# A change to a kernel

A Trainium2 kernel in Tile. Each change is traced through the code before it is run; then its result is given, and at the end why.

## The inputs

From the reference program:

~~~python
D_MODEL = 1024
BATCH = 1
SEQ = 2048
DEPTH = 1
DEC_BATCH = 1
DEC_SEQ = 512
PAST_LEN = 128
GRID_W = 64
D_MIX = D_MODEL
N_MIXERS = 4
GROUP_W = D_MIX // N_MIXERS
HEAD_DIM = 64
GROUP_HEADS = GROUP_W // HEAD_DIM
EPS = 1e-6
SGU_CHUNK = 128
DN_HEADS = GROUP_HEADS
DN_DK = HEAD_DIM
DN_DV = HEAD_DIM
DN_CHUNK = 64
CONV_K = 5
DN_CONV_CH = DN_HEADS * (2 * DN_DK + DN_DV)
ATT_HEADS = GROUP_HEADS
ATT_KV_HEADS = 2
ATT_QBLOCK = 128
ROPE_THETA = 10000.0
ROPE_AXIS_DIM = HEAD_DIM // 2
ROPE_FREQS = ROPE_AXIS_DIM // 2
POOL_WINDOWS = (2, 4, 8, 16)
POOL_GROUP = GROUP_W // len(POOL_WINDOWS)
IN_WIDTHS = (
    GROUP_W, GROUP_W, GROUP_W,
    DN_HEADS * DN_DK, DN_HEADS * DN_DK, DN_HEADS * DN_DV,
    DN_HEADS * DN_DV, 2 * DN_HEADS, 2 * DN_HEADS,
    ATT_HEADS * HEAD_DIM, ATT_KV_HEADS * HEAD_DIM,
    ATT_KV_HEADS * HEAD_DIM, ATT_HEADS * HEAD_DIM,
    GROUP_W, GROUP_W,
)
IN_COLS = sum(IN_WIDTHS)
kernel_name = "hybrid_parallel_group_encoder"
~~~

The reference program's inputs, by name, type and shape:

~~~text
x_prompt: float32 [1, 2048, 1024]
x_sample: float32 [1, 512, 1024]
norm_w: float32 [1, 1024]
w_in: float32 [1, 1024, 3088]
sgu_w: float32 [1, 4, 128, 128]
sgu_b: float32 [1, 4, 128]
conv_w: float32 [1, 5, 768]
a_log: float32 [1, 2, 4]
dt_bias: float32 [1, 2, 4]
dn_norm_w: float32 [1, 64]
q_norm_w: float32 [1, 64]
k_norm_w: float32 [1, 64]
pool_w: float32 [1, 4, 64, 64]
pool_scale: float32 [1, 256]
w_out: float32 [1, 1024, 1024]
~~~

## The kernel

This version passes the check below. Parts that the changes do not touch are left out, as marked.

~~~python
from contextlib import ExitStack
import concourse.bass as bass
import concourse.tile as tile
from concourse import mybir
from concourse._compat import with_exitstack
F32 = mybir.dt.float32
F16 = mybir.dt.float16
I32 = mybir.dt.int32
AF = mybir.ActivationFunctionType
ALU = mybir.AluOpType
AX = mybir.AxisListType
PSUM = bass.MemoryType.PSUM
# ... lines 13 to 20 left out
EARLY = 4
# ... lines 22 to 37 left out
class Trunk:
# ... lines 39 to 44 left out
        self.I, self.O = ins, outs
# ... lines 46 to 48 left out
        self.NB, self.NT = self.T // 512, self.T // 128
        self.seqs = [(0, NP), (NP, NS)]
        self.first = {s // 512 for s, n in self.seqs}
        self.last = {(s + n) // 512 - 1 for s, n in self.seqs}
    def rsqrt_pool(self, pool, y, x, shape, tag):
        G, V = self.nc.gpsimd, self.nc.vector
        t = pool.tile(shape, F32, tag=tag + "_t", name=tag + "_t", bufs=2)
        V.tensor_scalar(y.bitcast(I32), x.bitcast(I32), -0.5, MAGIC, op0=ALU.mult, op1=ALU.add)
        for _ in range(3):
# ... lines 58 to 62 left out
        V = self.nc.vector
        t = pool.tile(shape, F32, tag=tag + "_t", name=tag + "_t", bufs=2)
        V.tensor_scalar(y.bitcast(I32), x.bitcast(I32), -0.5, MAGIC, op0=ALU.mult, op1=ALU.add)
        for _ in range(3):
# ... lines 67 to 70 left out
    def pool(self, ctx, name, bufs=1, side="left"):
        p = ctx.enter_context(self.tc.tile_pool(name=name, bufs=bufs, side=side, reuse_waits="tile"))
        self.pools.append((name, p))
        return p
    def split3(self, parts, x, V=None):
        V = V or self.nc.vector
        for i, p in enumerate(parts):
            V.tensor_copy(p, x)
            if i < 2:
                V.tensor_tensor(x, x, p, op=ALU.subtract)
    def bank(self, tag, shape, name):
# ... lines 82 to 94 stand in the diff
        return self.st.tile([128, 8, 128], F32, tag="wst", name="wst")
    def split_w_sb(self, t, w):
        nc = self.nc
        nc.scalar.activation(t[:, 0], w, AF.Copy, scale=WS)
        nc.vector.scalar_tensor_tensor(t[:, 1], w, WS, t[:, 0], op0=ALU.mult, op1=ALU.subtract)
    def mm_fm(self, ps, w, x):
        *_, last = self.mm_parts(ps, w, x)
        return last
# ... lines 103 to 110 stand in the diff
            for p, v in zip(ps, w):
                for i, (a, b) in enumerate(((0, 0), (1, 0), (0, 1))):
                    mm = self.nc.tensor.matmul(p, v[:, a, k, :], x[k][:, b, :], start=k + i == 0, stop=k == 7 and i == 2)
            if mid and k == MID:
                mid(mm.ins)
        return mm.ins
    def consts(self, ctx):
        tc, nc, I = self.tc, self.nc, self.I
        self.cp = cp = self.pool(ctx, "const")
        self.nw = cp.tile([128, 8], F32, name="nw")
        self.ident = cp.tile([128, 128], F32, name="ident")
        self.ps = ctx.enter_context(tc.tile_pool(name="psum", bufs=1, space=PSUM))
# ... lines 123 to 140 stand in the diff
        self.LCJ = cp.tile([128, NT, 8], F32, name="lcj")
        self.C16 = cp.tile([128, NT, 3, 8], F16, name="c16")
        self.EG = [cp.tile([128, NT, 4], F32, name=f"eg{i}") for i in range(2)]
        self.NEG = [cp.tile([128, NT, 4], F32, name=f"neg{i}") for i in range(2)]
        self.KDS = [cp.tile([128, NT, 4], F32, name=f"kds{i}") for i in range(2)]
        self.EGT = cp.tile([128, NT, 8], F32, name="egt")
        self.RQK = cp.tile([128, NT, 8], F32, name="rqk")
    def load(self, name, shape, src=None, pool=None):
        t = (pool or self.cp).tile(shape, F32, tag=name, name=name)
        self.nc.sync.dma_start(t, self.I[name] if src is None else src)
        return t
    def late_consts(self, p):
        nc, I, cp = self.nc, self.I, self.cp
# ... lines 154 to 163 left out
        self.id16 = cp.tile([128, 128], F16, name="id16")
        nc.vector.tensor_copy(self.id16, self.ident)
        self.dnw = cp.tile([128, 1], F32, name="dnw")
        for i in range(2):
            nc.sync.dma_start(self.dnw[i * 64:i * 64 + 64, :], I["dn_norm_w"].rearrange("(p o) -> p o", o=1))
        self.mc = [load("mcf", [128, 128]), load("mcb", [128, 128])]
        self.sel = cp.tile([24, 8], F16, name="sel")
        nc.gpsimd.dma_start(self.sel, I["sel"])
    def phase1(self):
        tc, nc, I = self.tc, self.nc, self.I
        V, A, G, PE = nc.vector, nc.scalar, nc.gpsimd, nc.tensor
        NB = self.NB
        with ExitStack() as ctx:
            P = lambda n, b: self.pool(ctx, n, b, "right")
            xp, ho, sp, rp = P("x1", 5), P("h1o", 1), P("s1", 2), P("raw", 2)
            wp, he, ep, gp = P("w1", 1), P("h1e", 1), P("e1", 2), P("gt", 1)
            W, C = {}, {}
# ... lines 181 to 189 stand in the diff
                nc.sync.dma_start(sgu, I["sguT"])
                C["b"] = sgb = gp.tile([128, 2, 128], F32, name="sgb")
                for h in range(4):
                    nc.sync.dma_start(sgb[(h % 2) * 64:(h % 2) * 64 + 64, h // 2, :],
                                      I["sgu_b"][h:h + 1, :].to_broadcast([64, 128]))
            raws, sums = {}, {}
            def row_sums(b):
                ss = sums[b] = sp.tile([128, 4], F32, tag="ssx", name="ssx")
                for tt in range(4):
                    t0 = b * 512 + tt * 128
                    xm = sp.tile([128, 1024], F32, tag="xm", name="xm")
                    nc.sync.dma_start(xm, I["x"][t0:t0 + 128, :])
                    A.activation(xm, xm, AF.Square, accum_out=ss[:, tt:tt + 1])
            def load_x(b):
                xt = []
                def load_xt(k):
                    if b == 0 and k > 4:
                        xk = ep.tile([128, 512], F32, tag="cv", name="xt") if k < 7 else \
                            ep.tile([128, 512], F32, tag="sq", name="xt", bufs=1)
                    else:
                        xk = xp.tile([128, 512], F32, tag="xt", name="xt")
# ... lines 211 to 241 left out
                r = sp.tile([128, 4], F32, tag="rx", name="rx")
                self.rsqrt(sp, r, ss, [128, 4], "rx")
                rb = self.bank("D", [128, 512], "rb")
# ... lines 245 to 258 stand in the diff
                raw = raws[b]
                sq_ps = self.bank("C", [128, 4, 4], "ssps")
                vs, keys = [], []
                for ct in range(6):
                    cv = ep.tile([128, 512], F32, tag="cv", name="cv")
                    if CVA:
                        A.activation(cv, raw[:, ct, 0:512], AF.Copy, scale=self.convw[:, ct, 0:1])
                    else:
                        V.tensor_scalar(cv, raw[:, ct, 0:512], self.convw[:, ct, 0:1], None, op0=ALU.mult)
                    for i in range(1, 5):
                        V.scalar_tensor_tensor(cv, raw[:, ct, i:i + 512], self.convw[:, ct, i:i + 1], cv,
                                               op0=ALU.mult, op1=ALU.add)
                    if ct < 4:
                        s, pair = 1 - ct // 2, ct % 2
                        dst = cv if s else ep.tile([128, 512], F32, tag=f"k{pair}", name="k", bufs=1)
                        A.activation(dst, cv, AF.Silu)
                        if not s:
                            keys.append(dst)
                        hl = ep.tile([128, 2, 512], F16, tag="hl", name="hl")
                        A.activation(hl[:, 0], dst, AF.Copy, scale=KSC)
                        V.scalar_tensor_tensor(hl[:, 1], dst, KSC, hl[:, 0], op0=ALU.mult, op1=ALU.subtract)
# ... lines 280 to 286 stand in the diff
                        sq = ep.tile([128, 512], F32, tag="sq", name="sq", bufs=1)
                        A.activation(sq, dst, AF.Square)
                        for tt in range(4):
                            PE.matmul(sq_ps[:, tt, pair:pair + 3:2], sq[:, tt * 128:(tt + 1) * 128],
                                      self.ones2, start=True, stop=True)
                    else:
                        v = ep.tile([128, 512], F32, tag=f"v{ct}", name="v", bufs=1)
                        C["silu"] = A.activation(v, cv, AF.Silu).ins
                        vs.append(v)
                x8 = ep.tile([128, 4, 8], F32, tag="x8", name="x8")
                V.tensor_scalar(x8[:, :, 4:8], sq_ps, EPS, None, op0=ALU.add)
                kv = ep.tile([128, 4, 2, 4, 64], F32, tag="kv", name="kv", bufs=1)
# ... lines 299 to 323 left out
                for tt in range(4):
                    if tt % 2 == 0:
                        tp = turn(tt // 2, vs)
# ... lines 327 to 333 stand in the diff
                for ct in range(6):
                    acc = self.bank("P", [128, 512], "acc")
                    self.mm_fm(acc, get_w(ct), xs)
                    A.activation(raw[:, ct, 2:514], acc, AF.Copy, scale=IWS)
# ... lines 338 to 346 left out
            def tmajor(b, xs):
                w = get_w("tm")
                av = ep.tile([128, 4, 256], F32, tag="av", name="av", bufs=1)
# ... lines 350 to 352 left out
                for tt in range(4):
                    t = b * 4 + tt
                    acc = self.bank("P", [128, 512], "acct")
# ... lines 356 to 362 stand in the diff
                    cv3 = acc[:, 256:384].rearrange("p (k d) -> p k d", k=2)
                    A.activation(vt[:, tt, :, 0:64], cv3, AF.Copy, scale=IWS)
                    V.scalar_tensor_tensor(vt[:, tt, :, 65:129], cv3, IWS, vt[:, tt, :, 0:64],
                                           op0=ALU.mult, op1=ALU.subtract)
                    A.activation(self.BA[:, t, :], acc[:, 384:400], AF.Copy, scale=IWS)
                nc.sync.dma_start(self.VT[b], vt.rearrange("p t k d -> p t (k d)"))
                sq = sp.tile([128, 16, 64], F32, tag="xm", name="sqa")
                A.activation(sq.rearrange("p a d -> p (a d)"), av.rearrange("p a d -> p (a d)"), AF.Square)
# ... lines 371 to 389 left out
            self.BA = gp.tile([128, self.NT, 16], F32, name="ba")
# ... lines 391 to 394 left out
            early = ho.tile([128, 2, 8, 512], F16, tag="xs", name="early").bitcast(F32).rearrange(
                "p a k (j c) -> p (a k j c)", c=128).rearrange("p (n k c) -> p n k c", n=4, k=8)
# ... lines 397 to 403 left out
            for b in range(NB):
                xs = nxt
# ... lines 406 to 410 left out
                av = tmajor(b, xs)
# ... lines 412 to 416 left out
    def gates(self, p):
        tc, nc, I = self.tc, self.nc, self.I
        V, A, G, PE = nc.vector, nc.scalar, nc.gpsimd, nc.tensor
# ... lines 420 to 431 left out
        V.tensor_scalar(b, b, 1.0, None, op0=ALU.add)
# ... lines 433 to 435 left out
        V.tensor_tensor(xa, al, bc(dt), op=ALU.add)
        V.scalar_tensor_tensor(e, xa, -1.0, xa, op0=ALU.mult, op1=ALU.min)
        A.activation(e, e, AF.Exp)
        V.tensor_scalar(u, e, 1.0, None, op0=ALU.add)
        A.activation(l, u, AF.Ln)
        V.scalar_tensor_tensor(u, u, -1.0, e, op0=ALU.add, op1=ALU.subtract)
        V.tensor_tensor(l, l, u, op=ALU.subtract)
        V.scalar_tensor_tensor(l, xa, 0.0, l, op0=ALU.max, op1=ALU.add)
# ... lines 444 to 447 left out
        V.tensor_tensor(rk2, rk, rk, op=ALU.mult)
# ... lines 449 to 473 left out
    SRC = ("bz0", "bz1", "QA", "QB", "C", "D", "cz0", "cz1", "dz0", "dz1", "au0", "au1", "az0", "az1")
    def fold(self):
        nc, I, G, PE, A = self.nc, self.I, self.nc.gpsimd, self.nc.tensor, self.nc.scalar
# ... lines 477 to 484 left out
    def weights(self, *names):
        nc, I, PE, A = self.nc, self.I, self.nc.tensor, self.nc.scalar
        off, src = 0, {}
        for n in self.SRC:
            wd = 64 if n in "CD" else 128
# ... lines 490 to 493 left out
        for n in names:
            self.W2[n] = self.wp.tile([128, 2, 8, 128], F16, tag=f"w2_{self.nw2 % 5}", name="w2")
            self.nw2 += 1
            w = self.stage()
            if n in fold:
                ct, cs, cd = fold[n]
                dxt = self.stage().rearrange("p a b -> p (a b)")
                nc.sync.dma_start(dxt, I["wdxT"][ct * 128:ct * 128 + 128, :])
                m = cs.stop - cs.start
                for kh in range(2):
                    fp = self.bank("F", [128, 4, 128], "foldp")
                    for k in range(4):
                        PE.matmul(fp[:, k, 0:m], dxt[:, (kh * 4 + k) * 128:(kh * 4 + k) * 128 + 128], self.bd[:, ct, cs],
                                  start=True, stop=True)
# ... lines 508 to 514 stand in the diff
        V, A, G, PE = nc.vector, nc.scalar, nc.gpsimd, nc.tensor
        NB, W = self.NB, self.W2
        if "qw" not in vars(self):
            wp = self.wp
            self.qw = qw = wp.tile([128, 4], F32, name="qw")
            nc.sync.dma_start(qw, I["qkw"])
            V.tensor_scalar(qw[:, 0:2], qw[:, 0:2], 0.125 * IWS, None, op0=ALU.mult)
            V.tensor_scalar(qw[0:64, 3:4], qw[0:64, 3:4], -1.0, None, op0=ALU.mult)
            self.pedge = wp.tile([128, 2, 2, 8], F32, name="pedge")
            nc.sync.dma_start(self.pedge, I["pedge"])
            self.pinv = wp.tile([128, 2], F32, name="pinv")
            nc.sync.dma_start(self.pinv, I["pinv"])
            self.rexp, self.blk = [], wp.tile([128, 8], F32, name="blk")
            nc.sync.dma_start(self.blk, I["blk"])
            for h in (4, 2):
                self.rexp.append(wp.tile([3 * h, 128], F16, name=f"rexp{h}"))
# ... lines 531 to 543 left out
        def gate(n, xs, dst, tags, acc=None):
            if acc is None:
                acc = self.bank(tags, [128, 512], "accz")
# ... lines 547 to 599 left out
        def pool_ready(b, f):
# ... lines 601 to 606 left out
                G.tensor_copy(before[:, 520:528], raw[:, 8:16])
                pool_block(b - 1, f)
            if b in self.last:
# ... lines 610 to 623 stand in the diff
            V.tensor_tensor(t[1], c, cs[:, 1], op=ALU.mult)
            V.tensor_tensor(a, a, cs[:, 0], op=ALU.mult)
            V.tensor_tensor(c, c, cs[:, 0], op=ALU.mult)
            V.tensor_tensor(a, a, t[1], op=ALU.subtract)
            V.tensor_tensor(c, c, t[0], op=ALU.add)
        def finish_q(b, q, rt):
# ... lines 630 to 634 left out
            for i in range(2):
                A.activation(s[:, 0, i], q[i], AF.Copy)
                V.tensor_tensor(s[:, 1, i], q[i], s[:, 0, i], op=ALU.subtract)
            store_qk(self.QS[b], s)
        def rope_k(kt, ks, cs):
            V.scalar_tensor_tensor(kt, kt, qw[:, 2:3], cs[:, 0], op0=ALU.mult, op1=ALU.mult)
            V.scalar_tensor_tensor(ks, ks, qw[:, 3:4], cs[:, 1], op0=ALU.mult, op1=ALU.mult)
            G.tensor_tensor(kt, kt, ks, op=ALU.add)
        def finish_k(b, kt, rt):
            s = ep.tile([128, 2, 2, 512], F16, tag="qk16", name="k16", bufs=1)[:, :, 0:1]
            with urgent():
                rb = norm_spread(rt, 2)
# ... lines 647 to 653 stand in the diff
                    late.pop(0)()
        urgent = lambda: tc.high_priority(offset=URG)
# ... lines 656 to 665 stand in the diff
            xs = xs or load_xs(b)
            for n in names:
                if n[0] in "bc":
                    z = tmp512("zz", ZT)
                    yield from gate(n, xs, z, tags)
                    nc.sync.dma_start(self.SZ[b]["bc".index(n[0]) * 2 + int(n[2])], z)
# ... lines 672 to 679 left out
                if n[0] == "a":
                    acc = self.bank(tags, [128, 512], "accu")
# ... lines 682 to 692 left out
        def chain(sq, h, finish):
            st = {}
# ... lines 695 to 701 left out
        for b in range(NB if stop is None else stop):
# ... lines 703 to 706 left out
            xs = load_xs(b)
            tags = tags_of(b)
            lo, hi = slice(0, 64), slice(64, 128)
            def col(n):
                acc = self.bank(tags, [128, 512], "accq")
# ... lines 712 to 716 left out
            if "QA" in names:
                q = [ep.tile([128, 512], F32, tag=f"q{i}", name="q", bufs=1) for i in range(2)]
                sqs = []
                for i, n in enumerate(("QA", "QB")):
                    acc, mm = col(n)
# ... lines 722 to 728 left out
            if "E" in names:
                acc, mm = col("E")
# ... lines 731 to 734 left out
            if "C" in names:
                kt, ks = [ep.tile([128, 512], F32, tag=f"k{i}", name="k", bufs=1) for i in range(2)]
                raw = new_raw(b, 0)
                ac, ad = (self.bank(tags, [128, 512], "accq") for _ in range(2))
                mm = self.mm_fm2((ac, ad), (W["C"], W["D"]), xs, later)
# ... lines 740 to 756 left out
    def phase3(self, kp, ap, wp, ep, e5, rest, post):
        tc, nc, I = self.tc, self.nc, self.I
        V, A, G, PE, NB = nc.vector, nc.scalar, nc.gpsimd, nc.tensor, self.NB
        if True:
# ... lines 761 to 777 left out
            def row_max(seq, b, h):
                s0, n, KA, KB, vt = seq
# ... lines 780 to 782 left out
                mm = ap.tile([128, 4, nsc], F32, tag="mm", name="mm")
# ... lines 784 to 798 left out
            def attn(seq, b, h, nxt):
                s0, n, KA, KB, vt = seq
                nst, kv = n // 128, h // 2
# ... lines 802 to 805 left out
                O = self.bank("O", [128, 4, 65], "O")
                for st in range(nst):
# ... lines 808 to 818 left out
                    for qt in range(4):
                        q = slice(qt * 128, qt * 128 + 128)
                        for i, (w, a, z) in enumerate(((0, 0, 65), (0, 65, 129), (1, 0, 65))):
                            mm = PE.matmul(O[:, qt, 0:z - a], p[:, w, q], v[:, a:z], start=st == 0 and qt == 0 and i == 0,
# ... lines 823 to 840 left out
            def outproj(b):
# ... lines 842 to 847 left out
                def units():
                    for tt in range(4):
# ... lines 850 to 865 left out
                        dst = self.O[0][t0:t0 + 128, :] if t0 < self.NP else self.O[1][t0 - self.NP:t0 - self.NP + 128, :]
# ... lines 867 to 883 left out
            def load_kv(s0, n):
                KA, KB = [], []
                vt = kp.tile([128, n // 512, 4, 2, 130], F16, tag=f"vt{s0}", name="vt3")
                for b in range(n // 512):
                    nc.sync.dma_start(vt[:, b].rearrange("p t k d -> p t (k d)"), self.VT[s0 // 512 + b])
                for kv in range(2):
# ... lines 890 to 901 stand in the diff
            work = []
            for s0, n in self.seqs:
                if True:
                    seq = load_kv(s0, n)
                work += [(seq, b, h) for b in range(s0 // 512, (s0 + n) // 512) for h in range(4)]
            with tc.high_priority(offset=2000000):
                for _ in row_max(*work[0]):
# ... lines 909 to 919 left out
    def run(self):
        tc = self.tc
        self.ropeng = tc.nc.gpsimd
        with ExitStack() as ctx:
            self.consts(ctx)
            self.st = self.pool(ctx, "wst", 2, "right")
            with ExitStack() as c1:
# ... lines 927 to 929 left out
                with ExitStack() as c2:
# ... lines 931 to 942 left out
                    wp = self.pool(c1, "wo")
# ... lines 944 to 954 left out
                self.phase3(kp, ap, wp, e3, lambda: self.pool(c1, "e5"), rest(), lambda b: post(po, b))
    def front(self, dp, dq):
        nc = self.nc
        V, A, G, PE = nc.vector, nc.scalar, nc.gpsimd, nc.tensor
        TTs = [dp.tile([128, 8, 128], F32, name=f"tt{d}") for d in range(2)]
        Tns = [dp.tile([128, 8, 64], F32, name=f"tn{d}") for d in range(2)]
        for x in TTs + Tns:
            G.memset(x, 0.0)
        done, st = [], {}
        def pre(t):
# ... lines 965 to 980 stand in the diff
                PE.matmul(gp, self.id16, self.neg[d].unsqueeze(1).to_broadcast([128, 4, 128]), start=True, stop=False,
                          skip_group_check=True)
                dt = dq.tile([128, 4, 128], F32, tag="dt", name="dt", bufs=3)
                for u in range(4):
                    PE.matmul(gp[:, u, :], self.sel[:, d * 4 + u:d * 4 + u + 1].to_broadcast([24, 128]), ct,
# ... lines 986 to 988 left out
                dts.append(dt)
            for d in range(2):
                nls.append(dp.tile([128, 4, 128], F32, tag="nl", name="nl", bufs=8 + 2 * EARLY))
            for par in range(2):
                kk = self.bank(grp, [128, 2, 2, 128], "kk")
                for pr in range(2):
                    for x in (kx, ky):
                        PE.matmul(kk[:, pr].rearrange("p s f -> p (s f)"), kx[:, par * 2 + pr, 0, :],
                                  x[:, par * 2 + pr].rearrange("p s f -> p (s f)"), start=x is kx, stop=x is ky)
                us = slice(par * 2, par * 2 + 2)
                for d in range(2):
                    V.scalar_tensor_tensor(nls[d][:, us, :], kk[:, :, 0, :], -1.0 / KSC ** 2, dts[d][:, us, :],
# ... lines 1001 to 1021 stand in the diff
            b = tds[0][0] // 4
            done.append(b)
            nf = dp.tile([128, 1056], F32, tag="lnl", name="lnl", bufs=1)
            xf = dp.tile([128, 1056], F32, tag="lx", name="lx", bufs=1)
# ... lines 1026 to 1028 left out
            nl, xt, nh, xh = sq(nf), sq(xf), halves(nf), halves(xf)
            nc.sync.dma_start(nf[:, 0:1024], self.DG[b])
            G.memset(xf, 0.0)
            G.memset(xf[:, 0:1024:33], 1.0)
            def dot(out, x, y, shape):
# ... lines 1034 to 1040 left out
            z = xt[:, 0:16, 16:32]
            for k in range(0, 16, 4):
                dot(z[:, k:k + 4, :], nl[:, 16:32, k:16].unsqueeze(1), xt[:, k:k + 4, k:16].unsqueeze(2), [128, 4, 16, 16 - k])
            for k in range(12, -4, -4):
                w = xt[:, 16:20 + k, 16 + k:20 + k].rearrange("p b a -> p a b")
                dot(z[:, :, k:k + 4], w.unsqueeze(1), z[:, :, 0:k + 4].unsqueeze(2), [128, 16, 4, k + 4])
            nc.sync.dma_start(self.XL[b], xf[:, 0:1024])
        def levels(t):
            nls = [[st.pop((t + j, d)) for j in range(2)] for d in range(2)]
# ... lines 1050 to 1062 stand in the diff
                    for B in range(4):
                        r = slice(B * 32, B * 32 + 32)
                        A.activation(TT[r, :, r], d32[r], AF.Copy)
                else:
                    tnd = d32
                    for B in range(4):
                        r = slice(B * 32, B * 32 + 32)
                        V.transpose(TT[r, :, r], d32[r])
                for j in range(2):
                    B = 2 * d + j
                    r = slice(B * 32, B * 32 + 32)
                    A.activation(Tn[r, :, j * 32:j * 32 + 32], tnd[r], AF.Copy)
# ... lines 1075 to 1097 left out
            for d, H, pr, sr in halves:
                if H == d:
                    c0 = pr.start - d * 64
# ... lines 1101 to 1104 left out
            z2p = self.bank("CE", [128, 8, 64], "z2p")
            z2 = dp.tile([128, 8, 64], F32, tag="z", name="z2", bufs=2)
            for u in range(8):
                for d, Pr, Sr in ends:
                    PE.matmul(z2p[Sr, u, :], at(d, u, Pr, Sr), Tns[d][Pr, u, :], start=True, stop=True,
                              tile_position=(Pr.start, Sr.start))
            A.activation(z2, z2p, AF.Copy)
            t2p = self.bank("CE", [128, 8, 64], "t2p")
            for u in range(8):
                for d, Pr, Sr in ends:
                    PE.matmul(t2p[Pr, u, :], z2[Sr, u, :], TTs[d][Sr, u, Sr], start=True, stop=True,
                              tile_position=(Sr.start, Pr.start))
# ... lines 1117 to 1127 stand in the diff
        V, A, G, PE = nc.vector, nc.scalar, nc.gpsimd, nc.tensor
        S = {}
# ... lines 1130 to 1143 stand in the diff
                            kds.unsqueeze(3).to_broadcast([128, 4, 2, 64]), op=ALU.mult)
            G.tensor_tensor(kv[:, 0], kv[:, 0], kds.to_broadcast([128, 4, 64]), op=ALU.mult)
            G.tensor_tensor(k16[:, 1], kv[:, 0].unsqueeze(2).to_broadcast([128, 4, 2, 64]), k16[:, 0], op=ALU.subtract)
            s = S.get((seq, d))
            up = self.bank("D", [128, 512], "up")
            ks = up.rearrange("p (q h d) -> p q h d", q=2, h=4)
            o = dp.tile([128, 4, 64], F32, tag="o", name="o", bufs=3)
            PAIRS = ((0, 0), (0, 1), (1, 0))
            each = lambda x: x.unsqueeze(2).to_broadcast([128, 4, 64])
            if s is None:
                S[seq, d] = dp.tile([128, 4, 64], F32, tag=f"S{seq}{d}", name="S", bufs=1)
# ... lines 1155 to 1170 left out
            av, su = ks[:, 0], ks[:, 1]
# ... lines 1172 to 1230 left out
        for q, (s0, n) in enumerate(self.seqs):
# ... lines 1232 to 1269 left out
def host_arrays(np, inp):
    g = {k: np.asarray(v) for k, v in inp.items()}
    xp, xs = g["x_prompt"][0], g["x_sample"][0]
    NP, NS = xp.shape[0], xs.shape[0]
    x = np.concatenate([xp, xs], 0)
    w = g["w_in"][0]
    names = ["au", "av", "az", "bq", "bk", "bv", "bz", "bb", "ba", "cq", "ck", "cv", "cz", "dx", "dz"]
    widths = [256, 256, 256, 256, 256, 256, 256, 8, 8, 256, 128, 128, 256, 256, 256]
    W, o = {}, 0
    for n, wd in zip(names, widths):
        W[n] = w[:, o:o + wd]
# ... lines 1281 to 1288 stand in the diff
    out["sguT"] = g["sgu_w"][0].transpose(2, 0, 1)
    out["sgu_b"] = g["sgu_b"][0]
    out["ident"] = np.eye(128, dtype=np.float32)
    o2 = np.zeros((128, 2), np.float32)
# ... lines 1293 to 1295 left out
    l, i = np.arange(128)[:, None], np.arange(128)[None, :]
    f4 = np.float32
    out["mgf"], out["mgb"] = (l <= i).astype(f4), (l >= i).astype(f4)
    out["mcf"], out["mcb"] = out["mgf"] - (l <= 63).astype(f4), out["mgb"] - (l >= 64).astype(f4)
    out["lgf"], out["lgb"] = (l > i).astype(f4), (l < i).astype(f4)
    out["negf"], out["negb"] = -60000.0 * (l > i).astype(f4), -60000.0 * (l < i).astype(f4)
    out["dt_bias"], out["a_log"] = g["dt_bias"][0].reshape(8), g["a_log"][0].reshape(8)
# ... lines 1303 to 1309 stand in the diff
    wcol = lambda v, part: v[qx(part) % 64]
    k0, k1 = (wcol(kn, i)[:64] for i in range(2))
    out["qkw"] = np.stack([wcol(qn, 0), wcol(qn, 1), np.concatenate([k0, k1]), np.concatenate([k1, k0])], 1)
    win = np.repeat(np.array([2, 4, 8, 16]), 64).reshape(2, 128)
    out["pinv"] = (1.0 / win).T.astype(f4)
    t = np.arange(8)[None, None, :]
    left = win[:, :, None] / (np.minimum(t, win[:, :, None] // 2) + win[:, :, None] // 2)
    right = win[:, :, None] / (np.minimum(8 - t, win[:, :, None] // 2) + win[:, :, None] // 2)
    out["pedge"] = np.stack([left, right], 2).transpose(1, 0, 2, 3).astype(f4)
    blk = np.zeros((128, 8), f4)
# ... lines 1320 to 1349 left out
~~~

## The check

Each version is built for the chip and then run in the instruction-level simulator with its race detector on. The run must end, and the outputs must be finite and agree with the reference within bounds. A version can fail by a data race, a semaphore race, a deadlock, NaN or inf, wrong values, a read of memory that it has not written, or a refusal by the build. The simulator fills memory that was never written with NaN and refuses most reads of bytes that still belong to an earlier tile. Tile gives a tile its slot at its first write; tiles of one tag take their slots in the order in which the code first writes them, while other ready work may be reordered; a deadlock over slots is found when the kernel is built. The race detector takes semaphore waits and drains, with what follows from them, as order. Queue order serves between TensorE's matmuls and transposes, except in the row-tile case below; on another engine it does not order a compute instruction's write after an earlier compute instruction's read, whatever the distance. It also counts as data races, when nothing orders them, two engines on one PSUM bank and 32-partition quadrant, reads included; two matmuls from different row tiles of one tiling mode into one bank and quadrant; and two Pool instructions in which different Q7 cores both read or both write the same 16 partitions, the cores being counted from each operand's start partition. A wait on an engine's compute instruction covers its earlier compute instructions. Most reads of SBUF or PSUM bytes last written under another tensor's name are refused, padding included.

## Change 1, to the kernel above

~~~diff
--- before.py
+++ after.py
@@ -82,13 +82,15 @@
         g = self.BANKS[tag]
         self.turn[tag] = self.turn.get(tag, -1) + 1
         return self.ps.tile(shape, F32, tag=g[self.turn[tag] % len(g)], name=name, bufs=1)
-    def split_w(self, pool, src, cols, tag, stage=None):
+    def packed(self, w, src, o, n):
+        self.nc.sync.dma_start(w[:, :, :n], src[:, 8 * o:8 * (o + n)].rearrange("p (k c) -> p k c", k=8))
+    def split_w(self, pool, src, o, cols, tag, stage=None):
         nc = self.nc
         t = pool.tile([128, 2, 8, cols], F16, tag=tag, name=tag)
         for c in range(0, cols, 128):
             n = min(128, cols - c)
             w = self.stage() if stage is None else stage
-            nc.sync.dma_start(w[:, :, :n], src[:, c:c + n].rearrange("(k p) c -> p k c", p=128))
+            self.packed(w, src, o + c, n)
             self.split_w_sb(t[:, :, :, c:c + n], w[:, :, :n])
         return t
     def stage(self):
@@ -103,8 +105,8 @@
     def mm_parts(self, ps, w, x):
         for k in range(8):
             for i, (a, b) in enumerate(((0, 0), (1, 0), (0, 1))):
-                xk = x[k][:, b, :] if isinstance(x, list) else x[:, b, k, :]
-                mm = self.nc.tensor.matmul(ps, w[:, a, k, :], xk, start=k + i == 0, stop=k == 7 and i == 2)
+                xk = x[k] if isinstance(x, list) else x[:, k]
+                mm = self.nc.tensor.matmul(ps, w[:, a, k, :], xk[:, b, :], start=k + i == 0, stop=k == 7 and i == 2)
             yield mm.ins
     def mm_fm2(self, ps, w, x, mid=None):
         for k in range(8):
@@ -123,18 +125,16 @@
         self.dram = ctx.enter_context(tc.tile_pool(name="dram", bufs=1, space=DRAM))
         NB, NT = self.NB, self.NT
         d = self.dram
-        self.XS = [d.tile([128, 2, 8, 512], F16, name=f"xs{b}") for b in range(NB)]
-        self.KX = [d.tile([4, 3, 64, 4, 2, 128], F16, name=f"kx{b}") for b in range(NB)]
-        self.KV = [d.tile([4, 128, 512], F32, name=f"kv{b}") for b in range(NB)]
+        self.XS = [d.tile([128, 8, 2, 512], F16, name=f"xs{b}") for b in range(NB)]
+        self.KXV = [d.tile([4, 192, 1024], F32, name=f"kxv{b}") for b in range(NB)]
         self.MIX = [[d.tile([128, 2, 512], F16, name=f"mix{b}_{f}") for f in range(8)] for b in range(NB)]
         self.DG = [d.tile([128, 1024], F32, name=f"dg{b}") for b in range(NB)]
         self.XL = [d.tile([128, 1024], F32, name=f"xl{b}") for b in range(NB)]
         self.OD = [d.tile([128, 4, 256], F32, name=f"od{b}") for b in range(NB)]
-        self.AT = [[d.tile([128, 2, 512], F16, name=f"at{t}_{i}") for i in range(2)] for t in range(NT)]
+        self.ATT = [[d.tile([2, 128, 2, 1024], F16, name=f"att{t}_{i}") for i in range(2)] for t in range(NT // 2)]
         self.SZ = [[d.tile([128, 512], F32, name=f"sz{b}_{f}") for f in range(4)] for b in range(NB)]
         self.QS = [d.tile([2, 4, 64, 512], F16, name=f"qs{b}") for b in range(NB)]
-        self.KS = [d.tile([2, 2, 64, 512], F16, name=f"ks{b}") for b in range(NB)]
-        self.TT = [[d.tile([128, 2, 512], F16, name=f"tt{t}_{i}") for i in range(2)] for t in range(NT)]
+        self.KS = [d.tile([2, 2, 64, n], F16, name=f"ks{s0}") for s0, n in self.seqs]
         self.DIF = [[d.tile([128, 512], F32, name=f"dif{b}_{f}") for f in range(2)] for b in range(NB)]
         self.MXD = [[d.tile([128, 512], F32, name=f"mxd{b}_{f}") for f in range(2)] for b in range(NB)]
         self.VT = [d.tile([128, 4, 260], F16, name=f"vt{b}") for b in range(NB)]
@@ -181,9 +181,9 @@
             def get_w(c, stage=None):
                 if c not in W:
                     if c == "tm":
-                        W[c] = self.split_w(wp, I["wtm"], 400, "wtm")
+                        W[c] = self.split_w(wp, I["wtm"], 0, 400, "wtm")
                     else:
-                        W[c] = self.split_w(wp, I["wg1"][:, c * 128:(c + 1) * 128], 128, f"w1_{c}", stage)
+                        W[c] = self.split_w(wp, I["wg1"], c * 128, 128, f"w1_{c}", stage)
                 return W[c]
             def sgu_consts():
                 C["w"] = sgu = gp.tile([128, 4, 128], F32, name="sgu")
@@ -245,14 +245,14 @@
                 for tt in range(4):
                     PE.matmul(rb[:, tt * 128:(tt + 1) * 128], r[:, tt:tt + 1].to_broadcast([128, 128]),
                               self.ident, start=True, stop=True)
-                xs = (ho if b % 2 else he).tile([128, 2, 8, 512], F16, tag="xs", name="xs")
+                xs = (ho if b % 2 else he).tile([128, 8, 2, 512], F16, tag="xs", name="xs")
                 for k in range(8):
                     stt = V.scalar_tensor_tensor(xt[k], xt[k], self.nw[:, k:k + 1], rb,
                                                  op0=ALU.mult, op1=ALU.mult)
-                    act = A.activation(xs[:, 0, k, :], xt[k], AF.Copy)
+                    act = A.activation(xs[:, k, 0, :], xt[k], AF.Copy)
                     if k == 3:
                         C["stt"], C["act"] = stt.ins, act.ins
-                    (V if b == 0 and k % 2 else G).tensor_tensor(xs[:, 1, k, :], xt[k], xs[:, 0, k, :], op=ALU.subtract)
+                    (V if b == 0 and k % 2 else G).tensor_tensor(xs[:, k, 1, :], xt[k], xs[:, k, 0, :], op=ALU.subtract)
                 nc.sync.dma_start(self.XS[b], xs)
                 return xs
             def conv(b):
@@ -280,7 +280,8 @@
                         for par in range(2):
                             rows = slice(par * 64, par * 64 + 64)
                             for p in range(3):
-                                nc.sync.dma_start(self.KX[b][:, p, :, par * 2 + pair, s, :].rearrange("t d f -> d t f"),
+                                c0 = ((par * 2 + pair) * 2 + s) * 128
+                                nc.sync.dma_start(self.KXV[b].bitcast(F16)[:, p * 64:p * 64 + 64, c0:c0 + 128].rearrange("t d f -> d t f"),
                                                   hl[rows, p % 2].rearrange("d (t f) -> d t f", t=4))
                         if not s:
                             continue
@@ -327,7 +328,8 @@
                     V.tensor_tensor(heads(kv[:, tt, 1]), turned(tp[:, tt % 2]),
                                     vsc[:, tt, :].rearrange("p (a b) -> p a b", a=2).unsqueeze(3).to_broadcast([128, 2, 2, 64]),
                                     op=ALU.mult)
-                nc.sync.dma_start(self.KV[b].rearrange("t p c -> p t c"), kv.rearrange("p t s h d -> p t (s h d)"))
+                nc.sync.dma_start(self.KXV[b][:, 0:128, 512:1024].rearrange("t p c -> p t c"),
+                                  kv.rearrange("p t s h d -> p t (s h d)"))
             def qkv(b, xs):
                 raw = rp.tile([128, 6, 516], F32, tag="raw", name="raw")
                 raws[b] = raw
@@ -356,7 +358,7 @@
                     n = 0
                     for k in range(8):
                         for a, c in ((0, 0), (0, 1), (1, 0)):
-                            PE.matmul(acc[:, 0:400], xs[:, a, k, tt * 128:(tt + 1) * 128], w[:, c, k, :],
+                            PE.matmul(acc[:, 0:400], xs[:, k, a, tt * 128:(tt + 1) * 128], w[:, c, k, :],
                                       start=n == 0, stop=n == 23)
                             n += 1
                     A.activation(av[:, tt, :], acc[:, 0:256], AF.Copy, scale=IWS)
@@ -508,7 +510,7 @@
                     A.activation(w[:, kh * 4:kh * 4 + 4, cd], fp[:, :, 0:m], AF.Copy)
             if n in src:
                 o, wd = src[n]
-                nc.sync.dma_start(w[:, :, 0:wd], I["wg2"][:, o:o + wd].rearrange("(k p) c -> p k c", p=128))
+                self.packed(w, I["wg2"], o, wd)
             self.split_w_sb(self.W2[n], w)
     def phase2(self, names, ep, shared, stop=None):
         tc, nc, I = self.tc, self.nc, self.I
@@ -610,14 +612,9 @@
                 G.memset(raw[:, 520:528], 0.0)
                 pool_block(b, f)
         def store_qk(dst, s):
-            if s.shape[2] == 2:
-                for half in range(2):
-                    for hl in range(2):
-                        nc.sync.dma_start(dst[hl, :, half * 32:half * 32 + 32, :], s[:, hl, half, :])
-            else:
-                for half in range(2):
-                    for hl in range(2):
-                        nc.sync.dma_start(dst[hl, :, half * 32:half * 32 + 32, :], s[half * 64:half * 64 + 64, hl, 0, :])
+            for half in range(2):
+                for hl in range(2):
+                    nc.sync.dma_start(dst[hl, :, half * 32:half * 32 + 32, :], s[:, hl, half, :])
         def rope_q(a, c, cs):
             t = [tmp512("rt", RT) for _ in range(2)]
             V.tensor_tensor(t[0], a, cs[:, 1], op=ALU.mult)
@@ -647,7 +644,11 @@
                 V.tensor_tensor(kt, kt, rb, op=ALU.mult)
             A.activation(s[:, 0, 0], kt, AF.Copy)
             G.tensor_tensor(s[:, 1, 0], kt, s[:, 0, 0], op=ALU.subtract)
-            store_qk(self.KS[b], s)
+            i = sum(b * 512 >= s0 + n for s0, n in self.seqs)
+            c = b * 512 - self.seqs[i][0]
+            for half in range(2):
+                for hl in range(2):
+                    nc.sync.dma_start(self.KS[i][:, hl, half * 32:half * 32 + 32, c:c + 512], s[half * 64:half * 64 + 64, hl, 0, :])
         def later(ins):
             if late:
                 with tc.issue_after(ins):
@@ -656,10 +657,10 @@
         late = self.late
         def load_xs(b):
             xs = []
-            for k in range(8):
-                x = self.xp.tile([128, 2, 512], F16, tag="xs2", name="xs2", bufs=8)
-                nc.sync.dma_start(x, self.XS[b][:, :, k, :])
-                xs.append(x)
+            for k in range(0, 8, 2):
+                x = self.xp.tile([128, 2, 2, 512], F16, tag="xs2", name="xs2", bufs=4)
+                nc.sync.dma_start(x, self.XS[b][:, k:k + 2])
+                xs += [x[:, 0], x[:, 1]]
             return xs
         def gates(b, xs=None):
             tags = tags_of(b)
@@ -890,12 +891,9 @@
                     ka = kp.tile([128, n], F16, tag=f"ka{s0}{kv}", name="ka")
                     kb = kp.tile([65, n], F16, tag=f"kb{s0}{kv}", name="kb")
                     (V if KBV else G).memset(kb[64:65, :], 1.0)
-                    for b in range(n // 512):
-                        kd = self.KS[s0 // 512 + b]
-                        c = slice(b * 512, b * 512 + 512)
-                        for hl in range(2):
-                            nc.sync.dma_start(ka[hl * 64:hl * 64 + 64, c], kd[hl, kv])
-                        nc.sync.dma_start(kb[0:64, c], kd[0, kv])
+                    kd = self.KS[self.seqs.index((s0, n))][kv]
+                    nc.sync.dma_start(ka, kd.rearrange("i d t -> (i d) t"))
+                    nc.sync.dma_start(kb[0:64], kd[0])
                     KA.append(ka)
                     KB.append(kb)
                 return s0, n, KA, KB, vt
@@ -965,16 +963,11 @@
             grp = "B" if done else "B0"
             kx, ky = [dq.tile([128, 4, 2, 128], F16, tag=f"kx{i}", name="kx", bufs=2) for i in range(2)]
             for i, x in enumerate((kx, ky)):
-                nc.sync.dma_start(x.rearrange("p h s f -> p (h s f)"),
-                                  self.KX[t // 4][t % 4, i:i + 2].rearrange("p d h s f -> (p d) (h s f)"))
-            if t % 4 == 0:
-                ctp = self.bank(grp, [128, 512], "ctp")
-                for i in range(4):
-                    PE.matmul(ctp[0:24, i * 128:i * 128 + 128], self.C16[:, t + i].rearrange("p k c -> p (k c)"), self.id16,
-                              start=True, stop=True)
-                st["ct"] = dq.tile([24, 512], F16, tag="ct", name="ct", bufs=1)
-                A.activation(st["ct"], ctp[0:24, :], AF.Copy)
-            ct = st["ct"][:, t % 4 * 128:t % 4 * 128 + 128]
+                nc.sync.dma_start(x.rearrange("p h s f -> p (h s f)"), self.KXV[t // 4].bitcast(F16)[t % 4, i * 64:i * 64 + 128, 0:1024])
+            ctp = self.bank(grp, [128, 128], "ctp")
+            PE.matmul(ctp[0:24], self.C16[:, t].rearrange("p k c -> p (k c)"), self.id16, start=True, stop=True)
+            ct = dq.tile([24, 128], F16, tag="ct", name="ct", bufs=1)
+            A.activation(ct, ctp[0:24], AF.Copy)
             dts, nls = [], []
             for d in range(2):
                 gp = self.bank(grp, [128, 4, 128], "gp")
@@ -1001,21 +994,27 @@
                                            op0=ALU.mult, op1=ALU.mult)
                     V.scalar_tensor_tensor(dts[d][:, us, :], kk[:, :, 1, :], 1.0 / KSC ** 2, dts[d][:, us, :],
                                            op0=ALU.mult, op1=ALU.mult)
+            if t % 2 == 0:
+                st["dg"] = dq.tile([128, 2, 2, 4, 32], F32, tag="dg", name="dg", bufs=1)
+            dg = st["dg"][:, :, t % 2]
             for d in range(2):
                 nl = nls[d]
-                dg = dq.tile([128, 4, 32], F32, tag="dg", name="dg", bufs=2)
                 for B in range(4):
                     r = slice(B * 32, B * 32 + 32)
                     if d == 0:
-                        V.transpose(dg[r], nl[r, :, r])
+                        V.transpose(dg[r, d], nl[r, :, r])
                     else:
-                        A.activation(dg[r], nl[r, :, r], AF.Copy)
-                l0 = (t % 4 * 2 + d) * 16
-                nc.sync.dma_start(self.DG[t // 4][l0:l0 + 16].rearrange("(u b) (r c) -> (b r) u c", u=4, r=32), dg)
+                        A.activation(dg[r, d], nl[r, :, r], AF.Copy)
+            if t % 2:
+                l0 = t // 2 % 2 * 64
+                nc.sync.dma_start(self.DG[t // 4][l0:l0 + 64].rearrange("(v b) (r c) -> (b r) v c", b=4, r=32),
+                                  st["dg"].rearrange("p d j u c -> p (d j u) c"))
+            for d in range(2):
+                nl = nls[d]
                 at = dq.tile([128, 2, 512], F16, tag="at16", name="at16", bufs=2)
                 A.activation(at[:, 0], dts[d].rearrange("p u f -> p (u f)"), AF.Copy)
                 G.tensor_tensor(at[:, 1], dts[d].rearrange("p u f -> p (u f)"), at[:, 0], op=ALU.subtract)
-                nc.sync.dma_start(self.AT[t][d], at)
+                nc.sync.dma_start(self.ATT[t // 2][d][t % 2, :, 0], at.rearrange("p i c -> p (i c)"))
                 st[t, d] = nl
         def lanes(tds):
             L = len(tds) * 16
@@ -1050,13 +1049,13 @@
             at = lambda d, j, rows, cols: nls[d][j // 4][rows, j % 4, cols]
             both = range(2)
             tnds = []
+            d32s = dp.tile([128, 2, 8, 32], F32, tag="d32", name="d32", bufs=1)
+            l0 = t // 2 % 2 * 64
+            nc.sync.dma_start(d32s.rearrange("p d v r -> p (d v) r"),
+                              self.XL[t // 4][l0:l0 + 64].rearrange("(v b) (c r) -> (b c) v r", b=4, c=32))
             for d in both:
                 TT, Tn = TTs[d], Tns[d]
-                d32 = dp.tile([128, 8, 32], F32, tag=f"d32{d}", name="d32", bufs=1)
-                for j in range(2):
-                    l0 = ((t + j) % 4 * 2 + d) * 16
-                    nc.sync.dma_start(d32[:, j * 4:j * 4 + 4], self.XL[t // 4][l0:l0 + 16].rearrange(
-                        "(u b) (c r) -> (b c) u r", u=4, c=32))
+                d32 = d32s[:, d]
                 if d == 0:
                     tnd = dp.tile([128, 8, 32], F32, tag="tnd", name="tnd", bufs=1)
                     V.transpose(tnd.rearrange("p u r -> p (u r)"), d32.rearrange("p u r -> p (u r)"))
@@ -1117,11 +1116,12 @@
             for d, Pr, Sr in ends:
                 TT = TTs[d]
                 A.activation(TT[Pr, :, Sr], t2p[Pr], AF.Copy)
-                t16 = dp.tile([128, 2, 8, 128], F16, tag="tt16", name="tt16", bufs=1)
-                A.activation(t16[:, 0], TT, AF.Copy)
-                (G if d else V).tensor_tensor(t16[:, 1], TT, t16[:, 0], op=ALU.subtract)
-                for j in range(2):
-                    nc.sync.dma_start(self.TT[t + j][d], t16[:, :, j * 4:j * 4 + 4].rearrange("p i u f -> p i (u f)"))
+                t16 = dp.tile([128, 2, 2, 512], F16, tag="tt16", name="tt16", bufs=1)
+                TTj = TT.rearrange("p (j u) f -> p j (u f)", j=2)
+                A.activation(t16[:, :, 0], TTj, AF.Copy)
+                (G if d else V).tensor_tensor(t16[:, :, 1], TTj, t16[:, :, 0], op=ALU.subtract)
+                nc.sync.dma_start(self.ATT[t // 2][d][:, :, 1].rearrange("j p c -> p j c"),
+                                  t16.rearrange("p j i f -> p j (i f)"))
         return pre, lanes, levels
     def recurrence(self, dp):
         nc = self.nc
@@ -1130,14 +1130,13 @@
         done = {}
         def rec(t, d, seq):
             b, tt = t // 4, t % 4
-            kx = dp.tile([128, 4, 2, 128], F16, tag="kx3", name="kx3", bufs=2)
-            nc.sync.dma_start(kx.rearrange("p h s f -> p (h s f)"),
-                              self.KX[b][tt, 0:2].rearrange("p d h s f -> (p d) (h s f)"))
-            kv = dp.tile([128, 2, 4, 64], F32, tag="kv2", name="kv2", bufs=2)
-            nc.sync.dma_start(kv.rearrange("p s h d -> p (s h d)"), self.KV[b][tt])
-            at, TT = [dp.tile([128, 2, 4, 128], F16, tag=n, name=n, bufs=2) for n in ("at2", "tt2")]
-            nc.sync.dma_start(at.rearrange("p i u f -> p i (u f)"), self.AT[t][d])
-            nc.sync.dma_start(TT.rearrange("p i u f -> p i (u f)"), self.TT[t][d])
+            kxv = dp.tile([128, 1024], F32, tag="kxv", name="kxv", bufs=2)
+            nc.sync.dma_start(kxv, self.KXV[b][tt, 0:128])
+            kx = kxv.bitcast(F16)[:, 0:1024].rearrange("p (h s f) -> p h s f", h=4, s=2)
+            kv = kxv[:, 512:1024].rearrange("p (s h d) -> p s h d", s=2, h=4)
+            att = dp.tile([128, 2, 2, 4, 128], F16, tag="att", name="att", bufs=2)
+            nc.sync.dma_start(att.rearrange("p a i u f -> p a (i u f)"), self.ATT[t // 2][d][t % 2])
+            at, TT = att[:, 0], att[:, 1]
             kds = self.KDS[d][:, t, :].unsqueeze(2)
             k16 = dp.tile([128, 2, 4, 2, 64], F16, tag="kd16", name="kd16", bufs=2)
             G.tensor_tensor(k16[:, 0], kv[:, 0].unsqueeze(2).to_broadcast([128, 4, 2, 64]),
@@ -1281,8 +1280,11 @@
         o += wd
     ph = np.concatenate([np.arange(64) + 64 * h for h in (0, 2, 1, 3)])
     out = {"x": x, "xT": x.T, "norm_w": g["norm_w"][0]}
-    out["wg1"] = np.concatenate([W["bq"][:, ph], W["bk"][:, ph], W["bv"][:, ph]], 1)
-    out["wtm"] = np.concatenate([W["av"], W["cv"], W["bb"], W["ba"]], 1)
+    def packed(w, widths):
+        o = np.cumsum([0] + widths)
+        return np.concatenate([w[:, a:b].reshape(8, 128, b - a).transpose(1, 0, 2).reshape(128, -1) for a, b in zip(o, o[1:])], 1)
+    out["wg1"] = packed(np.concatenate([W["bq"][:, ph], W["bk"][:, ph], W["bv"][:, ph]], 1), [128] * 6)
+    out["wtm"] = packed(np.concatenate([W["av"], W["cv"], W["bb"], W["ba"]], 1), [128, 128, 128, 16])
     cw = g["conv_w"][0]
     cw = np.concatenate([cw[:, i * 256:(i + 1) * 256][:, ph] for i in range(3)], 1)
     out["convw"] = cw.T.reshape(6, 128, 5).transpose(1, 0, 2)
@@ -1303,7 +1305,7 @@
     out["dn_norm_w"] = g["dn_norm_w"][0]
     qx = lambda part: np.concatenate([h * 64 + a * 32 + part * 16 + np.arange(16) for h in range(4) for a in range(2)])
     cat = [W["bz"], W["cq"][:, qx(0)], W["cq"][:, qx(1)], W["ck"][:, qx(0)[:64]], W["ck"][:, qx(1)[:64]], W["cz"], W["dz"], W["au"], W["az"]]
-    out["wg2"] = np.concatenate(cat, 1)
+    out["wg2"] = packed(np.concatenate(cat, 1), [64 if n in "CD" else 128 for n in Trunk.SRC])
     out["wdxT"] = W["dx"].T
     out["pool_w"], out["pool_scale"] = g["pool_w"][0], g["pool_scale"][0]
     qn, kn = g["q_norm_w"][0], g["k_norm_w"][0]
~~~

### Trace

**Step 1, the hunks in order.**
- `packed`, `split_w`: weight DMAs read a host-packed layout, with a new argument `o`.
- `mm_parts`: x becomes k-major.
- DRAM tiles: XS is `[128,8,2,512]`; KX and KV become `KXV` `[4,192,1024]` F32; AT and TT become `ATT` `[2,128,2,1024]`; KS is one tile per sequence.
- `get_w`: new arguments.
- xs tile and its writers: k-major.
- conv: the KX and KV stores go into KXV.
- `tmajor`: xs index.
- `weights`: the wg2 load.
- `store_qk`, `finish_k`: the KS store.
- `load_xs`: four paired tiles, tag `xs2`.
- `load_kv`: whole-sequence loads.
- `pre`: KXV reads, `ctp` and `ct` per t, `dg` per pair of t, ATT store.
- `levels`: one `d32`, then the joined `t16` store.
- `rec`: `kxv` and `att` tiles.
- host: `packed` for wg1, wtm, wg2.

**Step 2, packed weights.** The host forms `w[:, a:b].reshape(8,128,b-a).transpose(1,0,2).reshape(128,-1)`, so chunk a starts at column 8a with element (p,k,c) at 8a+k(b-a)+c. The device reads `src[:, 8*o:8*(o+n)]` as `(k c)` with k=8.
- wg1: o = c*128 for c = 0..5, n = 128. Widths are six of 128.
- wtm: o = 0, 128, 256, 384 with n = 128, 128, 128, 16. Widths `[128,128,128,16]` agree, and the last slice is columns 3072 to 3200.
- wg2: the concatenation is 256+128+128+64+64+4·256 = 1664. SRC has twelve names of 128 and two of 64, also 1664. `n in "CD"` is true only for C and D. Boundaries: QA 256, QB 384, C 512, D 576, cz0 640, all equal.

The table `src` is filled in left-out lines, but its loop header prints the same widths. The destination `w[:, :, :n]` has shape `[128,8,n]`, also for the `early` slices.

**Step 3, k-major x.** Writers are `xs[:, k, 0, :]` and `xs[:, k, 1, :]`. Readers are `x[:, k]` then `[:, b, :]`, and `xs[:, k, a, ...]` in `tmajor`, so (a, k) is consistent. `early` keeps its old shape at 16384 bytes, equal to the new tile of that tag. In `load_xs`, k = 0, 2, 4, 6 each load `[128,2,2,512]`, and the two views `x[:,0]`, `x[:,1]` are `[128,2,512]`. `mm_fm2` indexes `x[k][:, b, :]`, which fits. Slots: 4·4096 against 8·2048 bytes, one block either way.

Could the coarser release close a cycle? A block's loads are all written at once before its matmuls, and the next block's tile 0 waits for k = 1 instead of k = 0 of matmuls traced earlier. That delays but adds no edge to later work in the printed lines.

**Step 4, KXV.** In F16 a row has 2048 columns. Stores go to rows `p*64 : p*64+64`, p = 0..2, at `c0 = ((par*2+pair)*2+s)*128`. First: 0. Last: ((3)*2+1)*128 = 896, ending at 1024. That is the old (h s f) order. KV takes F32 columns 512 to 1024, bytes 2048 to 4096, and F16 columns 0 to 1024 are bytes 0 to 2048, so they are disjoint.

`pre` reads rows `i*64 : i*64+128`: 0–127 and 64–191, F16 columns 0:1024, all written. `rec` reads rows 0:128 over all 1024 F32 columns: p = 0 and 1 plus all of KV, also written. Rows 128–191 of the KV half are unwritten and unread.

Does an F32 view of F16 pairs make a false NaN? An fp32 NaN or infinity has a high half with magnitude at least 0x7F80. A finite F16 stays below 0x7C00. No false NaN arises, and an F32 to F32 DMA has no cast.

In SBUF, `kxv.bitcast(F16)[:, 0:1024]` and `kxv[:, 512:1024]` are disjoint, so the in-place `kv[:, 0]` product leaves kx intact. A size-changing bitcast of a tile is already in use (`early`). Whether the dependency tracking counts bytes across two dtypes rests on the builder; nothing printed contradicts it.

**Step 5, KS.** Seqs are (0,2048) and (2048,512). For b = 0, i = 0 and c = 0. For b = 3, 1536 ≥ 2048 is false, so i = 0 and c = 1536. For b = 4, 2048 ≥ 2048 gives i = 1 and c = 0. The store `KS[i][:, hl, half*32.., c:c+512]` is `[2,32,512]` from 64 partitions, (kv, 32) as before. The load `kd = KS[..][kv]` is `[2,64,n]`. `(i d)` puts hl at row hl*64, as the old loop did. `kb[0:64]` takes hl = 0, and row 64 is the memset. Each byte is stored before `load_kv` in program order. `store_qk` keeps its q branch.

**Step 6, ctp and ct.** `ctp[0:24]` gets `C16[:, t]` as stationary `[128,24]` and `id16` as moving, giving `[24,128]` in one bank; ACT reads only 24 partitions. `ct` has one slot: the write for t+1 waits for the `gp` matmuls of t. Those need a bank whose previous tile is drained by already traced work. Each bank tile of `pre` (ctp, gp, gp, kk, kk) is consumed before the next is traced, so the shifted rotation makes no cycle for any length of `BANKS[grp]`. Its value is left out.

**Step 7, dg and DG.** At even t a tile `[128,2,2,4,32]` is made, and `dg = [:, :, t%2]`. V writes d = 0 and ACT writes d = 1. `dg[r, d]` is `[32,4,32]`, the old operand shape. At odd t one DMA stores `(d j u)` = 16 as v to rows l0 + v*4 + b. t = 1: l0 = 0; t = 3: l0 = 64; t = 5: block 1, l0 = 0. Rows 0–127 are complete after t%4 = 3.

Is the lane order changed, (j,d) to (d,j)? Yes. `lanes` loads all of `DG[b]` one lane per partition, and its visible products stay inside a partition. `XL` keeps the order. Does the order of t matter? Old `st["ct"]` already needed t%4 = 0 first in each group; the caller is left out, and ascending order is assumed.

One slot: the next dg waits for the odd t's DMA, traced before it. Space: dg goes from 1024 to 2048 bytes, ct from 1024 to 256.

**Step 8, levels.** The DMA gives d32s v = d*8 + j*4 + u, and `d32s[:, d]` restores j*4+u, matching `nls[d][j // 4][.., j % 4, ..]`. For t%4 = 2, l0 = 64, equal to DG's rows. Transpose operands have unchanged shapes. `levels(t)` takes t and t+1; with odd t the old XL index would wrap to the first rows of the same block at t%4 = 3, though t+1 lies in the next one, so even t fits.

**Step 9, ATT.** `at` goes to `[t%2, :, 0]` as (i c) = 1024. `t16` `[128,2,2,512]` goes to `[:, :, 1]` with j first, each (i, u f). `rec` reads `[t%2]` as `[128,2,1024]`, viewed `a i u f`. Both halves are written before the read, and the tile dependency covers both. Space is 4096 bytes per buffer, as at plus TT before. `bufs=1` for t16 is unchanged.

**Step 10, weighing.** Layouts, offsets and written ranges agree everywhere. No new engine operand is illegal, and no wait disappears. The riskiest access is the mixed-type read `nc.sync.dma_start(kxv, self.KXV[b][tt, 0:128])`. It is closed by the stores at `p * 64:p * 64 + 64, c0:c0 + 128` and `[:, 0:128, 512:1024]`, which cover it exactly. What remains is hidden caller order and byte tracking under bitcast. The forecast is a pass.

Verdict before the run: it passes the check (chance of passing: 85 in 100).

### Result

The version passed the check. It also gave the right result on a Trainium2 chip.

## Why change 1 passed

A near version produced NaN or inf:

~~~text
NonfiniteError: kv_1149 has 8139 nan elements, 1.5523910522460938%
~~~

From that version to this one (the hunks that bear on the fault; one other is left out):

~~~diff
--- before.py
+++ after.py
@@ -127,5 +127,5 @@
         d = self.dram
         self.XS = [d.tile([128, 8, 2, 512], F16, name=f"xs{b}") for b in range(NB)]
-        self.KXV = [d.tile([4, 192, 2048], F16, name=f"kxv{b}") for b in range(NB)]
+        self.KXV = [d.tile([4, 192, 1024], F32, name=f"kxv{b}") for b in range(NB)]
         self.MIX = [[d.tile([128, 2, 512], F16, name=f"mix{b}_{f}") for f in range(8)] for b in range(NB)]
         self.DG = [d.tile([128, 1024], F32, name=f"dg{b}") for b in range(NB)]
@@ -282,5 +282,5 @@
                             for p in range(3):
                                 c0 = ((par * 2 + pair) * 2 + s) * 128
-                                nc.sync.dma_start(self.KXV[b][:, p * 64:p * 64 + 64, c0:c0 + 128].rearrange("t d f -> d t f"),
+                                nc.sync.dma_start(self.KXV[b].bitcast(F16)[:, p * 64:p * 64 + 64, c0:c0 + 128].rearrange("t d f -> d t f"),
                                                   hl[rows, p % 2].rearrange("d (t f) -> d t f", t=4))
                         if not s:
@@ -329,6 +329,6 @@
                                     vsc[:, tt, :].rearrange("p (a b) -> p a b", a=2).unsqueeze(3).to_broadcast([128, 2, 2, 64]),
                                     op=ALU.mult)
-                nc.sync.dma_start(self.KXV[b][:, 0:128, 1024:2048].rearrange("t p c -> p t c"),
-                                  kv.rearrange("p t s h d -> p (t s h d)").bitcast(F16).rearrange("p (t c) -> p t c", t=4))
+                nc.sync.dma_start(self.KXV[b][:, 0:128, 512:1024].rearrange("t p c -> p t c"),
+                                  kv.rearrange("p t s h d -> p t (s h d)"))
             def qkv(b, xs):
                 raw = rp.tile([128, 6, 516], F32, tag="raw", name="raw")
@@ -1131,8 +1131,8 @@
         def rec(t, d, seq):
             b, tt = t // 4, t % 4
-            kxv = dp.tile([128, 2048], F16, tag="kxv", name="kxv", bufs=2)
+            kxv = dp.tile([128, 1024], F32, tag="kxv", name="kxv", bufs=2)
             nc.sync.dma_start(kxv, self.KXV[b][tt, 0:128])
-            kx = kxv[:, 0:1024].rearrange("p (h s f) -> p h s f", h=4, s=2)
-            kv = kxv.bitcast(F32)[:, 512:1024].rearrange("p (s h d) -> p s h d", s=2, h=4)
+            kx = kxv.bitcast(F16)[:, 0:1024].rearrange("p (h s f) -> p h s f", h=4, s=2)
+            kv = kxv[:, 512:1024].rearrange("p (s h d) -> p s h d", s=2, h=4)
             att = dp.tile([128, 2, 2, 4, 128], F16, tag="att", name="att", bufs=2)
             nc.sync.dma_start(att.rearrange("p a i u f -> p a (i u f)"), self.ATT[t // 2][d][t % 2])
~~~

The weak place is one DRAM tile that holds F16 keys and F32 kv data, because the nonfinite check likely reads each DMA operand in the dtype of its view. That rule comes from the message.

The near version stored kv through `kv.rearrange("p t s h d -> p (t s h d)").bitcast(F16)`. Its message counts 8139 NaN in `kv_1149`. The tile holds 128·4·2·4·64 = 262144 F32 values, so 524288 F16 halves, and 8139/524288 is the printed 1.55239%. Only the F16 view gives that total. An arbitrary low half has all five exponent bits set about once in 32, so about 1/64 of all halves, or 1.56%: finite F32 values, misread.

In this version `self.KXV[b][:, 0:128, 512:1024]` takes kv as F32, so no half is judged alone. The keys are stored through `self.KXV[b].bitcast(F16)` as finite F16. `nc.sync.dma_start(kxv, self.KXV[b][tt, 0:128])` then reads key pairs as F32. This is safe: an F32 NaN or infinity needs a high half of magnitude at least 0x7F80, while finite F16 stays below 0x7C00. Both sides are F32, so nothing is cast.

The near version was not run on a chip; its equal-dtype copy would likely have moved the same bytes.

The trace in hindsight. Step 4 decided it. It asked whether an F32 view of F16 pairs can make a false NaN and closed the question with 0x7F80 against 0x7C00. It did not consider the opposite view, F32 data seen as F16, which is what failed in the near version.

Recounted: 1664 wg2 columns, `c0` from 0 to 896, 64 DG rows per pair of t, 4096 bytes per `att` buffer.

Step 2 rested on the hidden filling of `src`, step 6 on the hidden `BANKS` and `gp` readers, step 7 on an assumed ascending t, and steps 4 and 10 left byte tracking under bitcast to the builder. The pass settles these for the simulator, and the chip result was right too.

To carry over. When a change packs F16 and F32 data into one DRAM tile, check the dtype view of every DMA on it: finite F16 pairs seen as F32 cannot be NaN, but the low halves of finite F32 values seen as F16 can, and the simulator's check then stops the run.
